# A change to a kernel

A Trainium2 kernel in Tile. Each change is traced through the code before it is run; then its result is given, and at the end why.

## The inputs

From the reference program:

~~~python
D_MODEL = 2048
BATCH = 1
SEQ = 256
DEPTH = 1
D_FF = 5632
GLA_HEADS = 4
GLA_DK = 128
GLA_DV = 256
GLA_CHUNK = 64
GLA_GATE_RANK = 16
GLA_GATE_NORMALIZER = 16.0
MOBA_HEADS = 8
MOBA_HEAD_DIM = 128
MOBA_BLOCK = 256
MOBA_TOPK = 3
MOBA_QUERY_CHUNK = 16
ALIBI_MAX_BIAS = 8.0
NORM_EPS = 1e-6
GLA_QK_WIDTH = GLA_HEADS * GLA_DK
GLA_V_WIDTH = GLA_HEADS * GLA_DV
MOBA_WIDTH = MOBA_HEADS * MOBA_HEAD_DIM
MIX_WIDTH = GLA_V_WIDTH + MOBA_WIDTH
IN_SIZES = (GLA_QK_WIDTH, GLA_QK_WIDTH, GLA_V_WIDTH, GLA_V_WIDTH, GLA_GATE_RANK, MOBA_WIDTH, MOBA_WIDTH, MOBA_WIDTH)
IN_WIDTH = 2 * GLA_QK_WIDTH + 2 * GLA_V_WIDTH + GLA_GATE_RANK + 3 * MOBA_WIDTH
kernel_name = "hybrid_gla_moba_macaron_layer"
_drawn_inputs = setup_inputs
def setup_inputs(seed: int = 0) -> dict:
    key = jax.random.key(seed)
    ks = jax.random.split(key, 18)
    L = DEPTH
    def normal(k, shape, fan_in):
        return jax.random.normal(k, shape, jnp.float32) * (fan_in ** -0.5)
    def gain(k, shape):
        return 1.0 + 0.05 * jax.random.normal(k, shape, jnp.float32)
    return {
        "x": jax.random.normal(ks[0], (BATCH, SEQ, D_MODEL), jnp.float32),
        "ffn1_pre_norm": gain(ks[1], (L, D_MODEL)),
        "ffn1_w_gate": normal(ks[2], (L, D_MODEL, D_FF), D_MODEL),
        "ffn1_w_up": normal(ks[3], (L, D_MODEL, D_FF), D_MODEL),
        "ffn1_w_down": normal(ks[4], (L, D_FF, D_MODEL), D_FF),
        "ffn1_post_norm": gain(ks[5], (L, D_MODEL)),
        "mix_pre_norm": gain(ks[6], (L, D_MODEL)),
        "w_in": normal(ks[7], (L, D_MODEL, IN_WIDTH), D_MODEL),
        "gla_w_decay_up": normal(ks[8], (L, GLA_GATE_RANK, GLA_QK_WIDTH), GLA_GATE_RANK),
        "gla_b_decay": 0.05 * jax.random.normal(ks[9], (L, GLA_QK_WIDTH), jnp.float32),
        "gla_out_norm": gain(ks[10], (L, GLA_DV)),
        "w_out": normal(ks[11], (L, MIX_WIDTH, D_MODEL), MIX_WIDTH),
        "mix_post_norm": gain(ks[12], (L, D_MODEL)),
        "ffn2_pre_norm": gain(ks[13], (L, D_MODEL)),
        "ffn2_w_gate": normal(ks[14], (L, D_MODEL, D_FF), D_MODEL),
        "ffn2_w_up": normal(ks[15], (L, D_MODEL, D_FF), D_MODEL),
        "ffn2_w_down": normal(ks[16], (L, D_FF, D_MODEL), D_FF),
        "ffn2_post_norm": gain(ks[17], (L, D_MODEL)),
    }
def setup_inputs(seed=0):
    import zlib
    import numpy as np
    out = dict(_drawn_inputs(seed))
    spreads = {}
    factors = {'gla_b_decay': 4.357, 'ffn2_post_norm': 3.577}
    for name, (base, spread) in spreads.items():
        noise = np.random.default_rng([zlib.crc32(name.encode()), seed]).standard_normal(out[name].shape)
        drawn = base * np.exp(spread * noise) if base else spread * noise
        out[name] = jnp.asarray(drawn.astype(out[name].dtype))
    for name, factor in factors.items():
        out[name] = (out[name] * factor).astype(out[name].dtype)
    return out
~~~

## The kernel

This version passes the check below.

~~~python
from collections import deque
from contextlib import ExitStack
import numpy as np
import concourse.bass as bass
import concourse.tile as tile
from concourse import mybir
from concourse._compat import with_exitstack
F32 = mybir.dt.float32
F32R = mybir.dt.float32r
AF = mybir.ActivationFunctionType
ALU = mybir.AluOpType
AX = mybir.AxisListType
PSUM = bass.MemoryType.PSUM
P = 128
D = 2048
KT = D // P
S = 256
NT = S // P
FF = 5632
NB = FF // 512
EPS = 1e-6
HG, DK, DV = 4, 128, 256
HM, HD = 8, 128
CH = 64
RANK = 16
GATE_NORM = 16.0
LEVELS = (1, 2, 4, 8, 16, 32, 64)
NL = len(LEVELS) + 1
NEG = -1.0e30
RAW = 5
RING = 8
NQ = 2
LEAD = 4
IZ = 5
DOWN_FFN = ((0, 8), (8, 16), (16, 24), (24, 32), (32, 42), (42, 44))
DOWN_MIX = ((0, 14), (14, 16))
FFN = [("up", 0, ()), ("up", 1, ()), ("up", 2, ())]
for _g in range(4):
    for _i, _ms in enumerate(((0, 1), (2, 3))):
        FFN += [("down", _g, _ms), ("up", 3 + 2 * _g + _i, ())]
FFN += [("down", 4, range(4)), ("down", 5, range(4))]
UNIT = [("q", 0), ("s", 4), ("s", 12), ("s", 5), ("s", 13), ("q", 1), ("s", 6), ("s", 14), ("s", 7), ("s", 15)]
@with_exitstack
def layer(ctx, tc, xT, x, wn, wpo, cst, msk, bdec, wup, wglr, gu1, dn1, win, wo, gu2, dn2, out):
    nc = tc.nc
    V, A, T, SY = nc.vector, nc.scalar, nc.tensor, nc.sync
    const = ctx.enter_context(tc.tile_pool(name="const", bufs=1))
    ring = ctx.enter_context(tc.tile_pool(name="ring", bufs=1))
    big = ctx.enter_context(tc.tile_pool(name="big", bufs=1))
    small = ctx.enter_context(tc.tile_pool(name="small", bufs=2))
    ps = ctx.enter_context(tc.tile_pool(name="ps", bufs=4, space=PSUM))
    source, forms = [], []
    def plan(src):
        forms.append(("w", len(source)))
        source.append(src)
    def plan_quad(w11, w12, w22, w21):
        forms.extend((kind, len(source)) for kind in ("w11", "t1", "t3", "w22", "t2", "w21", "t4"))
        source.extend((w11, w12, w22, w21))
    def plan_down(w, g, ms):
        n = w.shape[0] // 4
        a, b = g
        for m in ms:
            for i in range(a // 2, b // 2):
                plan(w[m * n + i])
    def plan_up(gu, b):
        gu = gu[b * 16:b * 16 + 16]
        if b == 0:
            for i in range(16):
                plan(gu[i])
            return
        for kind, i in UNIT:
            if kind == "q":
                plan_quad(gu[i], gu[8 + i], gu[8 + NQ + i], gu[NQ + i])
            else:
                plan(gu[i])
    def plan_ffn(gu, dn):
        for kind, i, ms in FFN:
            if kind == "up":
                plan_up(gu, i)
            else:
                plan_down(dn, DOWN_FFN[i], ms)
    plan_ffn(gu1, dn1)
    for i in range(96):
        plan(win[i])
    for g in DOWN_MIX:
        plan_down(wo, g, range(4))
    plan_ffn(gu2, dn2)
    raws, ready, sums = [], [], []
    read, used, freed = [0], [0], [0]
    sum_pool = [None]
    def load(cuts=1):
        i = len(raws)
        n = source[i].shape[-1]
        raw = ring.tile([P, 1024], F32, name="raw", bufs=RAW)
        w = n // cuts
        for c in range(0, n, w):
            SY.dma_start(raw[:, c:c + w], source[i][:, c:c + w])
        raws.append(raw)
    def split(w, cuts=1):
        hi = ring.tile([P, 1024], F32R, name="whi", bufs=RING)
        lo = ring.tile([P, 1024], F32R, name="wlo", bufs=RING)
        n = 1024 // cuts
        for c in range(0, 1024, n):
            c = slice(c, c + n)
            A.activation(hi[:, c], w[:, c], AF.Copy)
            V.tensor_tensor(lo[:, c], w[:, c], hi[:, c].bitcast(F32), ALU.subtract)
        ready.append((hi, lo))
    def added(name, a, b):
        t = sum_pool[0].tile([P, 1024], F32, name=name, tag="sum", bufs=2)
        V.tensor_tensor(t, a, b, ALU.add)
        sums.append(t)
    NEEDS = {"w": 1, "w11": 2, "t1": 3, "t3": 3, "w22": 3, "t2": 3, "w21": 4, "t4": 4}
    ENDS = {"w": 1, "w11": 1, "t1": 1, "t3": 2, "w22": 3, "t2": 3, "w21": 4, "t4": 4}
    def can_prep():
        i = len(ready)
        if i >= len(forms) or i - freed[0] >= RING:
            return False
        kind, r = forms[i]
        return len(raws) >= r + NEEDS[kind] and (kind[0] != "t" and kind != "w11" or sum_pool[0] is not None)
    def prep(cuts=1):
        kind, r = forms[len(ready)]
        w = raws[r:r + 4]
        if kind == "w" or kind == "w11":
            if kind == "w11":
                added("t1", w[0], w[1])
            split(w[0], cuts)
        elif kind == "t1":
            added("t2", sums[-1], w[2])
            split(sums[-2])
        elif kind == "t3":
            added("t3", w[1], w[2])
            split(sums[-1])
        elif kind == "w22":
            split(w[2])
        elif kind == "t2":
            split(sums[-2])
        elif kind == "w21":
            V.tensor_tensor(sums[-2], sums[-2], w[3], ALU.add)
            split(w[3])
        else:
            split(sums[-2])
        read[0] = r + ENDS[kind]
    def ahead():
        more = True
        while more:
            more = False
            while len(raws) < min(len(source), read[0] + RAW):
                load()
            if can_prep():
                prep()
                more = True
    def take():
        i = used[0]
        used[0] += 1
        ahead()
        got, ready[i] = ready[i], None
        return got
    def done():
        freed[0] += 1
        ahead()
    side = deque()
    def step():
        while side:
            try:
                return next(side[0])
            except StopIteration:
                side.popleft()
    def idle(n):
        for _ in range(n):
            yield
    def flush():
        while side:
            step()
    def warm(x):
        A.activation(small.tile([P, 1], F32, name="warm"), x, AF.Sqrt)
    eps = const.tile([P, 1], F32, name="eps")
    V.memset(eps, EPS)
    warm(eps)
    wns = const.tile([P, 50], F32, name="wns")
    SY.dma_start(wns, wn)
    wpre = [wns[:, i * KT:(i + 1) * KT] for i in range(3)]
    wgla = wns[:, 48:50]
    h = big.tile([P, NT, D], F32, name="h")
    xh = big.tile([P, KT, 2 * S], F32R, name="xh")
    f = big.tile([P, 4, NT, 512], F32, name="f")
    cs = const.tile([P, 256], F32, name="cs")
    ident, ones = cs[:, 0:128], cs[:, 128:256]
    def post_weight(wpost, i, scale, half):
        n = D // 2
        SY.dma_start(wpost, bass.AP(tensor=wpo.tensor, offset=wpo.offset + i * D + half * n, ap=[[0, P], [1, n]]))
        if scale != 1.0:
            A.activation(wpost, wpost, AF.Copy, scale=scale)
    def pt():
        return ps.tile([P, 2, 512], F32, name="pt")
    def refined(root, v):
        w = root.shape[-1]
        t = lambda name: small.tile([P, w], F32, name=name + str(w), bufs=4)
        r0, a, rc = t("rs_r"), t("rs_a"), t("rs_c")
        V.reciprocal(r0, root)
        V.tensor_tensor(a, r0, r0, ALU.mult)
        V.tensor_tensor(a, a, v, ALU.mult)
        V.scalar_tensor_tensor(rc, a, 1.5, r0, op0=ALU.add, op1=ALU.mult)
        return rc
    def rstd_tok(parts, n):
        t = lambda name: small.tile([P, 1], F32, name=name, bufs=4)
        ss, s, v = t("rt_q"), t("rt_s"), t("rt_v")
        V.tensor_reduce(ss, parts, AX.X, ALU.add)
        A.activation(s, ss, AF.Sqrt, bias=eps, scale=1.0 / n)
        V.tensor_scalar(v, ss, -0.5 / n, -0.5 * EPS, op0=ALU.mult, op1=ALU.add)
        return refined(s, v)
    def row_of(cols):
        p = pt()
        row = p[:, 0, 0:len(cols) * P]
        for j, c in enumerate(cols):
            T.matmul(row[:, j * P:(j + 1) * P], c.to_broadcast([P, P]), ident, start=True, stop=True)
        return row
    def rstd(groups, n):
        w = len(groups) * NT
        p = pt()
        col = p[:, 0, 0:w]
        for j in range(w):
            parts = groups[j // NT]
            c = slice(j % NT * P, (j % NT + 1) * P)
            for i, q in enumerate(parts):
                T.matmul(p[:, 0, j:j + 1], q[:, c], ones[:, 0:1], start=i == 0, stop=i == len(parts) - 1)
        s = small.tile([P, w], F32, name="rs_s")
        v = small.tile([P, w], F32, name="rs_v")
        A.activation(s, col, AF.Sqrt, bias=eps, scale=1.0 / n)
        V.tensor_scalar(v, col, -0.5 / n, -0.5 * EPS, op0=ALU.mult, op1=ALU.add)
        rc = refined(s, v)
        return row_of([rc[:, j:j + 1] for j in range(w)])
    def rb(r, n):
        return r[:, None, :].to_broadcast([P, n, S])
    def mm4(p2, hi, lo, k0, first, last):
        hv, lv = (x.rearrange("p (k c) -> p k c", k=2) for x in (hi, lo))
        for k in range(2):
            a = xh[:, k0 + k, :]
            for j in range(4):
                o = p2[j // 2][:, j % 2]
                c = slice(j * P, (j + 1) * P)
                T.matmul(o, hv[:, k, c], a, start=first and k == 0, stop=False)
                T.matmul(o[:, S:], lv[:, k, c], a[:, 0:S], start=False, stop=last and k == 1)
    def xrhs(k):
        return xh[:, k, :]
    def mmt(o, t, slot, ks, first, last, lhs):
        hv, lv = (x.rearrange("p (k c) -> p k c", k=2) for x in slot)
        for i, k in enumerate(ks):
            a = lhs(k)
            hi, lo = a[:, t * P:(t + 1) * P], a[:, S + t * P:S + (t + 1) * P]
            T.matmul(o, hi, hv[:, i], start=first and i == 0, stop=False)
            T.matmul(o, hi, lv[:, i], start=False, stop=False)
            T.matmul(o, lo, hv[:, i], start=False, stop=last and i == 1)
    def total(dst, p, tmp):
        b = tmp.tile([P, 2, S], F32, name="tb")
        A.activation(b, p[:, :, S:], AF.Copy)
        V.tensor_tensor(dst, p[:, :, 0:S], b, ALU.add)
    def columns(p, late=None):
        n0 = 0
        if late is not None:
            lead = []
            for t in range(NT):
                late.chunk(t, 0)
                late.chunk(t, 1)
                for i in range(LEAD):
                    if t == 0:
                        lead.append(take())
                    mmt(p[:, t], t, lead[i], (2 * i, 2 * i + 1), i == 0, False, xrhs)
                    if t == 0 and i == 1:
                        late.update(1)
                    if t == 1:
                        done()
            for t in range(NT):
                late.chunk(t, 2)
                late.chunk(t, 3)
            n0 = LEAD
        for i in range(n0, 8):
            slot = take()
            for t in range(NT):
                mmt(p[:, t], t, slot, (2 * i, 2 * i + 1), i == 0, i == 7, xrhs)
            done()
            step()
    ss = [small.tile([P, 4], F32, name="ss%d" % t) for t in range(NT)]
    def down(g, ms, lhs):
        a, b = g
        n = (b - a) // 2
        for m in ms:
            p = pt()
            for i in range(n):
                slot = take()
                for t in range(NT):
                    mmt(p[:, t], t, slot, (a + 2 * i, a + 2 * i + 1), i == 0, i == n - 1, lhs)
                done()
                step()
            if a == 0:
                A.activation(f[:, m], p, AF.Copy)
            else:
                V.tensor_tensor(f[:, m], f[:, m], p, ALU.add)
    def down_last(g, lhs, wpost, fin):
        a, b = g
        n = (b - a) // 2
        warm(eps)
        slots = []
        for t in range(NT):
            for m in range(4):
                p = pt()[:, t]
                for i in range(n):
                    if t == 0:
                        slots.append(take())
                    mmt(p, t, slots[m * n + i], (a + 2 * i, a + 2 * i + 1), i == 0, i == n - 1, lhs)
                    if t == 1:
                        done()
                d = f[:, m, t]
                V.tensor_tensor(d, d, p, ALU.add)
                A.activation(p, d, AF.Square, accum_out=ss[t][:, m:m + 1])
                V.tensor_tensor(d, d, wpost[m // 2][:, m % 2], ALU.mult)
            fin(t, ss[t])
    class Late:
        def __init__(self, w):
            self.w = w
            self.hs = [small.tile([P, 4], F32, name="hs%d" % t) for t in range(NT)]
            self.rc = [None] * NT
            self.r = {}
            self.p = {}
            self.rr = None
        def after(self, t, ss):
            self.r[t] = rstd_tok(ss, D)
            if t == 0:
                self.update(0)
        def update(self, t):
            for m in range(4):
                c = h[:, t, m * 512:(m + 1) * 512]
                V.scalar_tensor_tensor(c, f[:, m, t], self.r[t], c, op0=ALU.mult, op1=ALU.add)
                A.activation(f[:, m, t], c, AF.Square, accum_out=self.hs[t][:, m:m + 1])
            self.rc[t] = rstd_tok(self.hs[t], D)
        def chunk(self, t, c):
            if c % 2 == 0:
                self.p[t] = pt()
            p = self.p[t][:, c % 2]
            for j in range(4):
                k = 4 * c + j
                T.transpose(p[:, j * P:(j + 1) * P], h[:, t, k * P:(k + 1) * P], ident)
            for j in range(4):
                k, w = 4 * c + j, self.w[:, 4 * c + j:4 * c + j + 1]
                self.split(k, t * P, P, p[:, j * P:(j + 1) * P], w)
        def split(self, k, c0, n, src, w):
            hi, lo = xh[:, k, c0:c0 + n], xh[:, k, S + c0:S + c0 + n]
            A.activation(hi, src, AF.Copy, scale=w)
            V.scalar_tensor_tensor(lo, src, w, hi.bitcast(F32), op0=ALU.mult, op1=ALU.subtract)
        def row(self):
            if self.rr is None:
                self.rr = small.tile([P, S], F32, name="rr")
                A.activation(self.rr, row_of(self.rc), AF.Copy)
            return self.rr
    def ffn(late, first, post, scale, fin):
        with ExitStack() as es:
            fp = es.enter_context(tc.tile_pool(name="ffn", bufs=1))
            sum_pool[0] = fp
            acts = {}
            rho = small.tile([P, 1], F32, name="rho")
            mix = fp.tile([P, 2, 4, 2 * NQ, P], F32R, name="mix", tag="mix")
            def mixed():
                while None in late.rc:
                    yield
                V.reciprocal(rho, late.rc[0])
                V.tensor_tensor(rho, rho, late.rc[1], ALU.mult)
                row = small.tile([P, P], F32, name="rrow", bufs=1)
                A.activation(row, row_of([rho]), AF.Copy)
                yield
                v = f.rearrange("p m t c -> p (m t c)").rearrange("p (k s) -> p k s", s=S)
                for k in range(0, 4 * NQ, 4):
                    c = v[:, k:k + 4]
                    V.tensor_tensor(c, xh[:, k:k + 4, 0:S].bitcast(F32), xh[:, k:k + 4, S:].bitcast(F32), ALU.add)
                    yield
                    V.tensor_tensor(c[:, :, P:], c[:, :, P:], row[:, None, :].to_broadcast([P, 4, P]), ALU.mult)
                    yield
                k0, k1 = slice(0, 2 * NQ), slice(2 * NQ, 4 * NQ)
                x11, x12, x21, x22 = v[:, k0, 0:P], v[:, k1, 0:P], v[:, k0, P:], v[:, k1, P:]
                m = v[:, 4 * NQ:8 * NQ].rearrange("p k s -> p (k s)").rearrange("p (n k s) -> p n k s", n=4, s=P)
                V.tensor_tensor(m[:, 0], x22, x21, ALU.subtract)
                V.scalar_tensor_tensor(m[:, 1], m[:, 0], -1.0, x11, op0=ALU.mult, op1=ALU.subtract)
                yield
                V.tensor_tensor(m[:, 2], x11, x21, ALU.subtract)
                V.tensor_tensor(m[:, 3], x12, m[:, 1], ALU.add)
                for i in range(0, 4, 2):
                    yield
                    A.activation(mix[:, 0, i:i + 2], m[:, i:i + 2], AF.Copy)
                    V.tensor_tensor(mix[:, 1, i:i + 2], m[:, i:i + 2], mix[:, 0, i:i + 2].bitcast(F32), ALU.subtract)
            def mlhs(i):
                return lambda k: mix[:, :, i, k]
            def xlhs(half, t):
                return lambda k: xh[:, 2 * NQ * half + k].rearrange("p (a s) -> p a s", a=2)[:, :, t * P:(t + 1) * P]
            def product(o, slot, q, lhs, first, last):
                hv, lv = (x.rearrange("p (k c) -> p k c", k=2) for x in slot)
                for i in range(2):
                    a = lhs(2 * q + i)
                    T.matmul(o, a[:, 0], hv[:, i], start=first and i == 0, stop=False)
                    T.matmul(o, a[:, 0], lv[:, i], start=False, stop=False)
                    T.matmul(o, a[:, 1], hv[:, i], start=False, stop=last and i == 1)
            def unit(b):
                p16, p57, p23, q4e = pt(), pt(), pt(), pt()
                into = {"w11": (p16[:, 0], xlhs(0, 0)), "t1": (p57[:, 0], mlhs(0)), "t3": (p57[:, 1], mlhs(2)),
                        "t2": (p16[:, 1], mlhs(1)), "w22": (p23[:, 1], mlhs(3)), "w21": (p23[:, 0], xlhs(1, 0)),
                        "t4": (q4e[:, 0], xlhs(1, 1))}
                s = fp.tile([P, NT, 512], F32, name="fs", bufs=2)
                u = fp.tile([P, NT, 512], F32, name="fu")
                nq, ns = 0, 0
                for kind, i in UNIT:
                    if kind == "q":
                        nq += 1
                        for _ in range(7):
                            name = forms[used[0]][0]
                            o, lhs = into[name]
                            alone = name in ("w11", "t1", "t3", "t2")
                            product(o, take(), i, lhs, nq == 1, alone and nq == NQ)
                            done()
                        if nq == NQ:
                            A.activation(s[:, 0], p16[:, 0], AF.Copy)
                            V.tensor_tensor(s[:, 1], p16[:, 1], s[:, 0], ALU.add)
                            V.tensor_tensor(u[:, 0], p57[:, 0], s[:, 1], ALU.add)
                            V.tensor_tensor(s[:, 1], p57[:, 1], s[:, 1], ALU.add)
                            V.tensor_tensor(u[:, 1], p57[:, 1], u[:, 0], ALU.add)
                    else:
                        ns += 1
                        slot = take()
                        j, k = i // 8, 2 * (i % 8)
                        end = ns > 2 * (8 - 2 * NQ) - 2
                        mmt(p23[:, j], 0, slot, (k, k + 1), False, end, xrhs)
                        mmt(q4e[:, j], 1, slot, (k, k + 1), j == 1 and ns == 2, end, xrhs)
                        done()
                        if nq == NQ:
                            step()
                V.tensor_tensor(s[:, 0], p23[:, 0], s[:, 0], ALU.add)
                V.tensor_tensor(u[:, 0], p23[:, 1], u[:, 0], ALU.subtract)
                V.scalar_tensor_tensor(s[:, 1], q4e[:, 0], rho, s[:, 1], op0=ALU.mult, op1=ALU.add)
                V.scalar_tensor_tensor(u[:, 1], q4e[:, 1], rho, u[:, 1], op0=ALU.mult, op1=ALU.subtract)
                A.activation(s, s, AF.Silu, scale=late.rc[0])
                V.scalar_tensor_tensor(s, u, late.rc[0], s, op0=ALU.mult, op1=ALU.mult)
                side.append(turned(b, s))
            def up(b):
                g2 = pt()
                columns(g2, late if b == 0 and not first else None)
                while None in late.rc:
                    step()
                s = fp.tile([P, NT, 512], F32, name="fs", bufs=2)
                for t in range(NT):
                    A.activation(s[:, t], g2[:, t], AF.Silu, scale=late.rc[t])
                u2 = pt()
                side.append(mixed())
                columns(u2)
                for t in range(NT):
                    V.scalar_tensor_tensor(s[:, t], u2[:, t], late.rc[t], s[:, t], op0=ALU.mult, op1=ALU.mult)
                flush()
                side.append(turned(b, s))
            def turned(b, s):
                yield
                p = pt()
                for j in range(4):
                    for t in range(NT):
                        T.transpose(p[:, j // 2, j % 2 * S + t * P:j % 2 * S + (t + 1) * P],
                                    s[:, t, j * P:(j + 1) * P], ident)
                src = p.rearrange("p a (j s) -> p (a j) s", s=S)
                a = fp.tile([P, 4, 2 * S], F32R, name="act", bufs=3)
                A.activation(a[:, :, 0:S], src, AF.Copy)
                V.tensor_tensor(a[:, :, S:], src, a[:, :, 0:S].bitcast(F32), ALU.subtract)
                acts[b] = a
                yield
            def arhs(k):
                return acts[k // 4][:, k % 4, :]
            for kind, i, ms in FFN:
                if kind == "down" and i < 5:
                    down(DOWN_FFN[i], ms, arhs)
                elif kind == "down":
                    down_last(DOWN_FFN[i], arhs, wpost, fin)
                else:
                    (up if i == 0 else unit)(i)
                if kind == "up" and i == 10:
                    both = fp.tile([P, 2, 4, 2 * NQ, P], F32, name="wpost", tag="mix")
                    both = both.rearrange("p a b c s -> p (a b c s)")
                    wpost = [both[:, h * 1024:h * 1024 + 1024].rearrange("p (m c) -> p m c", m=2) for h in range(2)]
                    for i in range(2):
                        post_weight(wpost[i], post, scale, i)
            sum_pool[0] = None
    def write_out(t, ss):
        r = rstd_tok(ss, D)
        for m in range(4):
            c = h[:, t, m * 512:(m + 1) * 512]
            V.scalar_tensor_tensor(c, f[:, m, t], r, c, op0=ALU.mult, op1=ALU.add)
            (SY if m % 2 == 0 else A).dma_start(out[t * P:(t + 1) * P, m * 512:(m + 1) * 512], c)
    late = Late(wpre[0])
    with tc.tile_pool(name="first", bufs=1) as first:
        hT = first.tile([P, KT, S], F32, name="hT")
        for k in range(0, KT, 2):
            SY.dma_start(hT[:, k:k + 2, :], xT[:, k:k + 2, :])
            if k in (0, 2, 4, 6, 10):
                load(2 if k == 0 else 1)
                prep(2 if k == 0 else 1)
        SY.dma_start(cs, cst[:, 0:256])
        for k in range(KT):
            late.split(k, 0, S, hT[:, k], late.w[:, k:k + 1])
    def first_norm():
        for t in range(NT):
            SY.dma_start(h[:, t], x[t * P:(t + 1) * P, :])
            yield
        for t in range(NT):
            for m in range(4):
                A.activation(f[:, m, t], h[:, t, m * 512:(m + 1) * 512], AF.Square, accum_out=late.hs[t][:, m:m + 1])
            late.rc[t] = rstd_tok(late.hs[t], D)
            yield
    side.append(first_norm())
    mixer_in = Late(wpre[1])
    ffn(late, True, 0, 0.5, mixer_in.after)
    with ExitStack() as es:
        mp = es.enter_context(tc.tile_pool(name="mix", bufs=1))
        tmp = es.enter_context(tc.tile_pool(name="mixt", bufs=2))
        late = mixer_in
        cm = mp.tile([P, 512], F32, name="cm")
        ms = mp.tile([P, NL, P], F32, name="ms")
        bd = mp.tile([P, HG * DK], F32, name="bd")
        wu = mp.tile([2 * RANK, HG * DK], F32, name="wu")
        gr = mp.tile([P, KT, RANK], F32, name="gr")
        gw = mp.tile([P, KT, 2 * RANK], F32R, name="gw")
        cum, bias = cm[:, 0:128], cm[:, 128:512]
        SY.dma_start(gr.rearrange("p k c -> p (k c)"), wglr)
        SY.dma_start(bd, bass.AP(tensor=bdec.tensor, offset=bdec.offset, ap=[[0, P], [1, HG * DK]]))
        SY.dma_start(wu, wup)
        SY.dma_start(cm, cst[:, 256:768])
        SY.dma_start(ms, msk)
        def quad(name):
            return mp.tile([P, 4, S], F32, name=name, tag="quad", bufs=4)
        def lvl(name):
            return mp.tile([P, HG, S], F32, name=name, tag="lv", bufs=3)
        def long(name):
            return mp.tile([P, HG, S], F32, name=name, tag="long", bufs=1)
        def flat(x, b):
            return x.rearrange("p h s -> p (h s)").rearrange("p (n b) -> p n b", b=b)
        def block_t(name, scale, act=None, every=None):
            p2 = (pt(), pt())
            for hc in range(8):
                hi, lo = take()
                mm4(p2, hi, lo, 2 * hc, hc == 0, hc == 7)
                done()
                step()
                if every is not None:
                    every(hc)
            q = quad(name)
            ts = [tmp.tile([P, 2, S], F32, name="bt") for _ in range(2)]
            for t, p in zip(ts, p2):
                total(t, p, tmp)
            side.append(scaled(q, ts, scale, act))
            return q
        def scaled(q, ts, scale, act):
            for j, t in enumerate(ts):
                d = q[:, 2 * j:2 * j + 2, :]
                V.scalar_tensor_tensor(d, t, scale, rb(late.row(), 2), op0=ALU.mult, op1=ALU.mult)
                if act is not None:
                    A.activation(d, d, act)
            yield
        def block_v(n, late_=None):
            p = pt()
            columns(p, late_)
            v = f[:, n]
            for t in range(NT):
                A.activation(v[:, t], p[:, t], AF.Copy, scale=late.rc[t])
            return v
        gv = [block_v(0, late), block_v(1)]
        gq = block_t("gq", DK ** -0.5)
        p = pt()[:, 0]
        A.activation(gw[:, :, 0:RANK], gr, AF.Copy)
        V.tensor_tensor(gw[:, :, RANK:], gr, gw[:, :, 0:RANK].bitcast(F32), ALU.subtract)
        for k in range(KT):
            T.matmul(p[:2 * RANK], gw[:, k], xh[:, k, :], start=k == 0, stop=k == KT - 1)
        gl = mp.tile([2 * RANK, S], F32, name="gl")
        A.activation(gl, p[:2 * RANK, S:], AF.Copy)
        V.tensor_tensor(gl, p[:2 * RANK, 0:S], gl, ALU.add)
        G = long("G")
        def tok(x):
            return x.rearrange("p h s -> p (h s)").rearrange("p (t c) -> p t c", t=NT)
        def decays():
            V.tensor_tensor(gl, gl, late.row()[:2 * RANK], ALU.mult)
            yield
            pz = pt()
            for t in range(NT):
                T.matmul(pz[:, t], gl[:, t * P:(t + 1) * P], wu, start=True, stop=True)
            z, e = tok(lvl("z")), tok(lvl("e"))
            V.tensor_tensor(z, pz, bd[:, None, :].to_broadcast([P, NT, HG * DK]), ALU.add)
            A.activation(e, z, AF.Abs)
            A.activation(e, e, AF.Exp, scale=-1.0)
            A.activation(e, e, AF.Ln, bias=1.0)
            V.scalar_tensor_tensor(z, z, 0.0, e, op0=ALU.min, op1=ALU.subtract)
            yield from idle(IZ)
            pg = pt().rearrange("p a b -> p (a b)").rearrange("p (h s) -> p h s", h=HG)
            for hd in range(HG):
                for t in range(NT):
                    T.matmul(pg[:, hd, t * P:(t + 1) * P], z[:, t, hd * DK:(hd + 1) * DK], cum, start=True, stop=True)
            A.activation(G, pg, AF.Copy)
        side.append(decays())
        gk = block_t("gk", 1.0)
        st = [mp.tile([P, HG, P], F32, name="st%d" % i) for i in range(3)]
        def decayed(s, dd):
            A.activation(dd, dd, AF.Exp)
            for half, src in enumerate((gk, gq)):
                c = slice(half * s, (half + 1) * s)
                V.tensor_tensor(flat(dd, 2 * s)[:, :, c], flat(src, 2 * s)[:, :, c], flat(dd, 2 * s)[:, :, c], ALU.mult)
            return dd
        def own():
            p = pt()
            pv = p.rearrange("p t (h c) -> p t h c", h=HG)
            for t in range(NT):
                c = slice(t * P, (t + 1) * P)
                for hd in range(HG):
                    T.matmul(pv[:, t, hd], gk[:, hd, c], gq[:, hd, c], start=True, stop=True)
            for t in range(NT):
                V.tensor_tensor(st[t], pv[:, t], ident[:, None, :].to_broadcast([P, HG, P]), ALU.mult)
        def level(s):
            dd = lvl("dd")
            gb, db = flat(G, 2 * s), flat(dd, 2 * s)
            ref = gb[:, :, s - 1:s].to_broadcast([P, HG * S // (2 * s), s])
            if s < CH:
                V.tensor_tensor(db[:, :, s:], gb[:, :, s:], ref, ALU.subtract)
            else:
                V.tensor_copy(db[:, :, s:], gb[:, :, s:])
            V.tensor_tensor(db[:, :, :s], ref, gb[:, :, :s], ALU.subtract)
            return decayed(s, dd)
        def level_scores(i, s, m):
            p = pt()
            half = P // 2
            for t in range(NT):
                c = slice(t * P, (t + 1) * P)
                for hd in range(HG):
                    q = m[:, hd, c].rearrange("p (n b) -> p n b", b=2 * s)[:, :, s:]
                    T.matmul(p[:, t, hd * half:(hd + 1) * half], m[:, hd, c], q, start=True, stop=True)
            mk = ms[:, i, :].bitcast(mybir.dt.int32).rearrange("p (n b) -> p n b", b=2 * s)[:, :, s:]
            n = P // (2 * s)
            for t in range(NT):
                V.copy_predicated(st[t].rearrange("p h (n b) -> p h n b", b=2 * s)[:, :, :, s:],
                                  mk[:, None].to_broadcast([P, HG, n, s]),
                                  p[:, t, 0:HG * half].rearrange("p (h n b) -> p h n b", h=HG, b=s))
        def cross():
            dd = lvl("dd")
            c = [slice(i * CH, (i + 1) * CH) for i in range(4)]
            def last(i):
                return G[:, :, (i + 1) * CH - 1:(i + 1) * CH].to_broadcast([P, HG, CH])
            V.tensor_tensor(dd[:, :, c[0]], last(0), G[:, :, c[0]], ALU.subtract)
            V.tensor_tensor(dd[:, :, c[0]], dd[:, :, c[0]], last(1), ALU.add)
            V.tensor_tensor(dd[:, :, c[1]], last(1), G[:, :, c[1]], ALU.subtract)
            V.tensor_copy(dd[:, :, c[2]], G[:, :, c[2]])
            V.tensor_tensor(dd[:, :, c[3]], G[:, :, c[3]], last(2), ALU.add)
            return decayed(P, dd)
        def cross_scores(m):
            p = pt()[:, 0].rearrange("p (h c) -> p h c", h=HG)
            for hd in range(HG):
                T.matmul(p[:, hd], m[:, hd, 0:P], m[:, hd, P:S], start=True, stop=True)
            A.activation(st[2], p, AF.Copy)
        def gla_scores():
            m = level(LEVELS[0])
            yield from idle(2)
            own()
            for i, s in enumerate(LEVELS):
                m2 = level(LEVELS[i + 1]) if i + 1 < len(LEVELS) else cross()
                level_scores(i, s, m)
                m = m2
                yield from idle(2)
            cross_scores(m)
        def gla_out(j):
            p = pt()
            for a in range(2):
                for e_ in range(2):
                    c = slice(a * DV + e_ * P, a * DV + (e_ + 1) * P)
                    o = p[:, a, e_ * S:(e_ + 1) * S]
                    hd = 2 * j + a
                    T.matmul(o[:, 0:P], gv[j][:, 0, c], st[0][:, hd], start=True, stop=True)
                    T.matmul(o[:, P:S], gv[j][:, 0, c], st[2][:, hd], start=True, stop=False)
                    T.matmul(o[:, P:S], gv[j][:, 1, c], st[1][:, hd], start=False, stop=True)
            go.append(lvl("go"))
            o = go[j]
            A.activation(o, p.rearrange("p a (e s) -> p (a e) s", e=2), AF.Copy)
            yield from idle(2)
            sq = []
            for a in range(2):
                sq.append(tmp.tile([P, 2, S], F32, name="sqo", tag="bt"))
                A.activation(sq[a], o[:, 2 * a:2 * a + 2], AF.Square)
            row = rstd([[x[:, 0], x[:, 1]] for x in sq], DV)
            for i in range(4):
                V.scalar_tensor_tensor(o[:, i], o[:, i], wgla[:, i % 2:i % 2 + 1],
                                       row[:, i // 2 * S:(i // 2 + 1) * S], op0=ALU.mult, op1=ALU.mult)
            yield
        def moba_scores(q, k, h0, lgs):
            p = pt()
            lg = tmp.tile([P, 2, 384], F32, name="lg")
            lgs.append(lg)
            for a in range(2):
                T.matmul(p[:, a, 0:128], q[:, h0 % 4 + a, 0:P], k[:, h0 % 4 + a, 0:P], start=True, stop=True)
                T.matmul(p[:, a, 128:384], q[:, h0 % 4 + a, P:S], k[:, h0 % 4 + a, 0:S], start=True, stop=True)
                V.scalar_tensor_tensor(lg[:, a], bias, 2.0 ** -(h0 + a + 1), p[:, a, 0:384], op0=ALU.mult, op1=ALU.add)
            yield from idle(2)
            sm = tmp.tile([P, 2, 2, 2], F32, name="sm")
            qs = (slice(0, 128), slice(128, 384))
            for t in range(NT):
                V.tensor_reduce(sm[:, 0, t, :], lg[:, :, qs[t]], AX.X, ALU.max, negate=True)
            for a in range(2):
                for t in range(NT):
                    A.activation(lg[:, a, qs[t]], lg[:, a, qs[t]], AF.Exp, bias=sm[:, 0, t, a:a + 1],
                                 accum_out=sm[:, 1, t, a:a + 1])
            V.reciprocal(sm[:, 1], sm[:, 1])
            for a in range(2):
                for t in range(NT):
                    V.tensor_scalar(lg[:, a, qs[t]], lg[:, a, qs[t]], sm[:, 1, t, a:a + 1], None, op0=ALU.mult)
            yield from idle(2)
        def moba_out(lgs, i, v, o, h0):
            lg = lgs[i]
            p = pt()
            for a in range(2):
                for j in range(3):
                    T.transpose(p[:, a, j * P:(j + 1) * P], lg[:, a, j * P:(j + 1) * P], ident)
            w = tmp.tile([P, 2, 384], F32, name="pw", bufs=1)
            A.activation(w, p[:, :, 0:384], AF.Copy)
            yield from idle(2)
            p = pt()
            for a in range(2):
                c = slice((h0 % 4 + a) * HD, (h0 % 4 + a + 1) * HD)
                T.matmul(p[:, a, 0:S], v[:, 0, c], w[:, a, 0:S], start=True, stop=False)
                T.matmul(p[:, a, P:S], v[:, 1, c], w[:, a, S:384], start=False, stop=True)
            A.activation(o[:, h0 % 4:h0 % 4 + 2, :], p[:, :, 0:S], AF.Copy)
            yield from idle(2)
        side.append(gla_scores())
        go, mo = [], []
        for j in range(2):
            side.append(gla_out(j))
        for half in range(2):
            h0 = 4 * half
            mq = block_t("mq", HD ** -0.5)
            mk = block_t("mk", 1.0)
            lgs = []
            for i in range(2):
                side.append(moba_scores(mq, mk, h0 + 2 * i, lgs))
            mv = block_v(2 + half)
            mo.append(lvl("mo") if half == 0 else long("mo"))
            for i in range(2):
                side.append(moba_out(lgs, i, mv, mo[half], h0 + 2 * i))
        def whole(kt, src):
            A.activation(xh[:, kt, 0:S], src, AF.Copy)
            V.tensor_tensor(xh[:, kt, S:], src, xh[:, kt, 0:S].bitcast(F32), ALU.subtract)
        def moba_rows(hc):
            if hc >= 4:
                for kt in (2 * hc - 8, 2 * hc - 7):
                    whole(kt, mo[kt // 4][:, kt % 4])
        g = block_t("g", 1.0, AF.Silu)
        flush()
        V.tensor_tensor(go[0], go[0], g, ALU.mult)
        g = block_t("g", 1.0, AF.Silu, moba_rows)
        flush()
        V.tensor_tensor(go[1], go[1], g, ALU.mult)
        for i in range(8):
            whole(8 + i, go[i // 4][:, i % 4])
        wpost = [quad("wpost%d" % i).rearrange("p (m j) s -> p m (j s)", m=2) for i in range(2)]
        for i in range(2):
            post_weight(wpost[i], 1, 1.0, i)
        ffn2_in = Late(wpre[2])
        down(DOWN_MIX[0], range(4), xrhs)
        down_last(DOWN_MIX[1], xrhs, wpost, ffn2_in.after)
    ffn(ffn2_in, False, 2, 0.5, write_out)
def _halves(w, cols):
    k, n = w.shape
    return w.reshape(k // 256, 2, P, n // cols, cols).transpose(3, 0, 2, 1, 4)
def _constants():
    i = np.arange(P)
    c = np.zeros((P, 768), np.float32)
    c[:, 0:128] = np.eye(P)
    c[:, 128:256] = 1.0
    same = (i[:, None] // CH) == (i[None, :] // CH)
    c[:, 256:384] = np.where((i[:, None] <= i[None, :]) & same, 1.0 / GATE_NORM, 0.0)
    c[:, 384:512] = np.where(i[None, :] <= i[:, None], i[None, :] - i[:, None], NEG)
    c[:, 512:640] = i[None, :] - i[:, None] - P
    c[:, 640:768] = c[:, 384:512]
    m = np.zeros((P, NL, P), np.float32)
    for n, s in enumerate(LEVELS):
        j, q = i[:, None], i[None, :]
        m[:, n] = (j // (2 * s) == q // (2 * s)) & (j % (2 * s) < s) & (q % (2 * s) >= s)
    m[:, NL - 1] = np.eye(P)
    return c, m
def _lay_out(x, ffn1_pre_norm, ffn1_w_gate, ffn1_w_up, ffn1_w_down, ffn1_post_norm, mix_pre_norm, w_in,
             gla_w_decay_up, gla_b_decay, gla_out_norm, w_out, mix_post_norm, ffn2_pre_norm, ffn2_w_gate,
             ffn2_w_up, ffn2_w_down, ffn2_post_norm):
    a = {}
    a["xT"] = x[0].T.reshape(KT, P, S).transpose(1, 0, 2)
    a["x"] = x[0]
    col = lambda w: w.reshape(-1, P).T
    a["wn"] = np.concatenate([col(w[0]) for w in (ffn1_pre_norm, mix_pre_norm, ffn2_pre_norm, gla_out_norm)], axis=1)
    a["wpo"] = np.concatenate([ffn1_post_norm, mix_post_norm, ffn2_post_norm])
    a["cst"], a["msk"] = _constants()
    a["bdec"] = gla_b_decay[0]
    a["wup"] = np.concatenate([gla_w_decay_up[0], gla_w_decay_up[0]])
    for n, (g, u, d) in (("1", (ffn1_w_gate, ffn1_w_up, ffn1_w_down)), ("2", (ffn2_w_gate, ffn2_w_up, ffn2_w_down))):
        a["gu" + n] = np.stack([_halves(g[0], 512), _halves(u[0], 512)], axis=1).reshape(-1, P, 1024)
        a["dn" + n] = _halves(d[0], 512).reshape(-1, P, 1024)
    w = w_in[0]
    o = np.cumsum([0, HG * DK, HG * DK, HG * DV, HG * DV, RANK, HM * HD, HM * HD, HM * HD])
    a["wglr"] = w[:, o[4]:o[5]].reshape(KT, P, RANK).transpose(1, 0, 2).reshape(P, KT * RANK)
    starts = [o[2], o[2] + 512, o[0], o[1], o[5], o[6], o[7], o[5] + 512, o[6] + 512, o[7] + 512, o[3], o[3] + 512]
    a["win"] = np.concatenate([_halves(w[:, s:s + 512], 512).reshape(-1, P, 1024) for s in starts])
    a["wo"] = _halves(np.concatenate([w_out[0][1024:], w_out[0][:1024]]), 512).reshape(-1, P, 1024)
    return {k: np.ascontiguousarray(v) for k, v in a.items()}
_ORDER = ["xT", "x", "wn", "wpo", "cst", "msk", "bdec", "wup", "wglr", "gu1", "dn1", "win", "wo", "gu2", "dn2"]
def kernel(**inputs):
    import concourse.bacc as bacc
    from concourse.bass_utils import run_bass_kernel_spmd
    arrays = _lay_out(**{k: np.asarray(v) for k, v in inputs.items()})
    nc = bacc.Bacc("TRN2", target_bir_lowering=False, num_devices=1, dynamic_dma_scratch_size=1024)
    args = [nc.dram_tensor("in_" + n, arrays[n].shape, mybir.dt.from_np(arrays[n].dtype), kind="ExternalInput").ap()
            for n in _ORDER]
    args.append(nc.dram_tensor("out_0", (S, D), F32, kind="ExternalOutput").ap())
    with tile.TileContext(nc) as tc:
        layer(tc, *args)
    r = run_bass_kernel_spmd(nc, [{"in_" + n: arrays[n] for n in _ORDER}], core_ids=[0])
    return np.ascontiguousarray(r.results[0]["out_0"])[None]
~~~

## The check

Each version is built for the chip and then run in the instruction-level simulator with its race detector on. The run must end, and the outputs must be finite and agree with the reference within bounds. A version can fail by a data race, a semaphore race, a deadlock, NaN or inf, wrong values, a read of memory that it has not written, or a refusal by the build. The simulator fills memory that was never written with NaN and refuses most reads of bytes that still belong to an earlier tile. Tile gives a tile its slot at its first write; tiles of one tag take their slots in the order in which the code first writes them, while other ready work may be reordered; a deadlock over slots is found when the kernel is built.

## Change 1, to the kernel above

~~~diff
--- before.py
+++ after.py
@@ -30,15 +30,16 @@
 RAW = 5
 RING = 8
 NQ = 2
-LEAD = 4
+LEAD = 8
 IZ = 5
-DOWN_FFN = ((0, 8), (8, 16), (16, 24), (24, 32), (32, 42), (42, 44))
-DOWN_MIX = ((0, 14), (14, 16))
+DOWN_FFN = ((0, 8), (8, 16), (16, 24), (24, 32), (32, 40), (40, 44))
+DOWN_MIX = ((0, 12), (12, 16))
 FFN = [("up", 0, ()), ("up", 1, ()), ("up", 2, ())]
 for _g in range(4):
     for _i, _ms in enumerate(((0, 1), (2, 3))):
         FFN += [("down", _g, _ms), ("up", 3 + 2 * _g + _i, ())]
 FFN += [("down", 4, range(4)), ("down", 5, range(4))]
+UNIT1 = [("s", 4), ("s", 12), ("s", 5), ("s", 13), ("s", 6), ("s", 14), ("q", 0), ("q", 1), ("s", 7), ("s", 15)]
 UNIT = [("q", 0), ("s", 4), ("s", 12), ("s", 5), ("s", 13), ("q", 1), ("s", 6), ("s", 14), ("s", 7), ("s", 15)]
 @with_exitstack
 def layer(ctx, tc, xT, x, wn, wpo, cst, msk, bdec, wup, wglr, gu1, dn1, win, wo, gu2, dn2, out):
@@ -68,7 +69,7 @@
             for i in range(16):
                 plan(gu[i])
             return
-        for kind, i in UNIT:
+        for kind, i in UNIT1 if b == 1 else UNIT:
             if kind == "q":
                 plan_quad(gu[i], gu[8 + i], gu[8 + NQ + i], gu[NQ + i])
             else:
@@ -264,14 +265,13 @@
                 for i in range(LEAD):
                     if t == 0:
                         lead.append(take())
-                    mmt(p[:, t], t, lead[i], (2 * i, 2 * i + 1), i == 0, False, xrhs)
-                    if t == 0 and i == 1:
+                    mmt(p[:, t], t, lead[i], (2 * i, 2 * i + 1), i == 0, i == 7, xrhs)
+                    if i in (0, 2):
+                        late.chunk(t, 2 + i // 2)
+                    if t == 0 and i == 2:
                         late.update(1)
                     if t == 1:
                         done()
-            for t in range(NT):
-                late.chunk(t, 2)
-                late.chunk(t, 3)
             n0 = LEAD
         for i in range(n0, 8):
             slot = take()
@@ -295,7 +295,7 @@
                 A.activation(f[:, m], p, AF.Copy)
             else:
                 V.tensor_tensor(f[:, m], f[:, m], p, ALU.add)
-    def down_last(g, lhs, wpost, fin):
+    def down_last(g, lhs, wpost, sq, fin):
         a, b = g
         n = (b - a) // 2
         warm(eps)
@@ -311,7 +311,7 @@
                         done()
                 d = f[:, m, t]
                 V.tensor_tensor(d, d, p, ALU.add)
-                A.activation(p, d, AF.Square, accum_out=ss[t][:, m:m + 1])
+                A.activation(sq, d, AF.Square, accum_out=ss[t][:, m:m + 1])
                 V.tensor_tensor(d, d, wpost[m // 2][:, m % 2], ALU.mult)
             fin(t, ss[t])
     class Late:
@@ -404,14 +404,19 @@
                 s = fp.tile([P, NT, 512], F32, name="fs", bufs=2)
                 u = fp.tile([P, NT, 512], F32, name="fu")
                 nq, ns = 0, 0
-                for kind, i in UNIT:
+                begun = set()
+                def first(name):
+                    new = name not in begun
+                    begun.add(name)
+                    return new
+                for kind, i in UNIT1 if b == 1 else UNIT:
                     if kind == "q":
                         nq += 1
                         for _ in range(7):
                             name = forms[used[0]][0]
                             o, lhs = into[name]
                             alone = name in ("w11", "t1", "t3", "t2")
-                            product(o, take(), i, lhs, nq == 1, alone and nq == NQ)
+                            product(o, take(), i, lhs, first(name), alone and nq == NQ)
                             done()
                         if nq == NQ:
                             A.activation(s[:, 0], p16[:, 0], AF.Copy)
@@ -424,8 +429,8 @@
                         slot = take()
                         j, k = i // 8, 2 * (i % 8)
                         end = ns > 2 * (8 - 2 * NQ) - 2
-                        mmt(p23[:, j], 0, slot, (k, k + 1), False, end, xrhs)
-                        mmt(q4e[:, j], 1, slot, (k, k + 1), j == 1 and ns == 2, end, xrhs)
+                        mmt(p23[:, j], 0, slot, (k, k + 1), first(("w21", "w22")[j]), end, xrhs)
+                        mmt(q4e[:, j], 1, slot, (k, k + 1), first(("t4", "e")[j]), end, xrhs)
                         done()
                         if nq == NQ:
                             step()
@@ -452,7 +457,7 @@
                 flush()
                 side.append(turned(b, s))
             def turned(b, s):
-                yield
+                yield from idle(3)
                 p = pt()
                 for j in range(4):
                     for t in range(NT):
@@ -470,7 +475,7 @@
                 if kind == "down" and i < 5:
                     down(DOWN_FFN[i], ms, arhs)
                 elif kind == "down":
-                    down_last(DOWN_FFN[i], arhs, wpost, fin)
+                    down_last(DOWN_FFN[i], arhs, wpost, fp.tile([P, NT, 512], F32, name="fu")[:, 0], fin)
                 else:
                     (up if i == 0 else unit)(i)
                 if kind == "up" and i == 10:
@@ -757,7 +762,8 @@
             post_weight(wpost[i], 1, 1.0, i)
         ffn2_in = Late(wpre[2])
         down(DOWN_MIX[0], range(4), xrhs)
-        down_last(DOWN_MIX[1], xrhs, wpost, ffn2_in.after)
+        sq = tmp.tile([P, 2, S], F32, name="tb").rearrange("p a s -> p (a s)")
+        down_last(DOWN_MIX[1], xrhs, wpost, sq, ffn2_in.after)
     ffn(ffn2_in, False, 2, 0.5, write_out)
 def _halves(w, cols):
     k, n = w.shape
~~~

### Trace

1. The diff, hunk by hunk.
 - `LEAD = 8`: all eight column slots are taken before the second token tile. `DOWN_FFN` and `DOWN_MIX` end in groups of 4 k-tiles.
 - `UNIT1`: six plain slots, then both quads, then two plain slots, for block 1 only. It is used in `plan_up` and in `unit`.
 - `columns`: chunks 2 and 3 move inside the lead loop, and `update(1)` moves to i == 2.
 - `down_last`: the square goes to `sq` (SBUF) instead of PSUM `p`. The FFN passes an "fu" tile, the mixer a "tb" tile.
 - `unit`: start flags come from `first(name)`.
 - `turned`: one `yield` becomes `yield from idle(3)`. This touches tags "fs" (bufs=2), "act" (bufs=3) and "pt" (bufs=4).

2. Can `LEAD = 8` overrun the ring? `can_prep` stops at `i - freed[0] >= RING` with RING 8. On entry freed equals used, say u. Takes u..u+7 need ready up to u+7, and u+7-u = 7 is below 8. At t == 1 each `mmt` is followed by `done()`, so slot u+8 is prepared after the last reader of slot u. Raws advance with `read[0] + RAW`. Exactly eight slots fit. `range(8, 8)` is empty, and stop comes at i == 7. This is sound.

3. Chunk order in `columns`. For t = 0: chunks 0 and 1, then matmul i=0 (k 0,1), chunk 2 (k 8..11), i=1, i=2, chunk 3 (k 12..15), `update(1)`, then i=3. Matmul i=4 reads k 8,9, already written. For t = 1, chunk(1,0) follows `update(1)`, which rewrote h[:,1], and chunks 2 and 3 again precede i=4. `self.p[t]` is drawn anew at even c, so chunk 3 uses the tile of chunk 2. No read precedes its write.

4. `down_last` with (40,44): n = 2, so 4*2 = 8 slots are taken during t = 0, which equals RING. The mixer's (12,16) gives the same count. In (32,40), k//4 is 8 and 9, and (40,44) reads acts[10]. `down(4)` supplies 16 steps, enough for turned(10).

5. The `sq` operand: ScalarE writes [P,512] F32 to SBUF. "fu" has bufs=1, and its previous holder, u of unit 10, is last read in unit 10. "tb" is 2*256 = 512 columns. Both are legal.

6. Start flags in `unit`. For UNIT1, ("s",4) has j=0: `first("w21")` is true for p23[:,0] and `first("t4")` for q4e[:,0]. ("s",12) starts w22 and "e". The later quads find those names begun and pass start=False; w11, t1, t3 and t2 start at the first quad. For UNIT, w21, w22 and t4 start in the first quad and "e" at ("s",12), as before. `end` is true at ns 7 and 8, the last write of each region. Back-to-back quads also keep the "sum" slots in order: t1' takes the slot of t2, whose last reader, the t4 split, precedes it. The local `first` shadows the flag only inside `unit`; `up` still sees the parameter.

7. When does turned(0) now run its transposes? `up(0)` ends with `flush()` and then `side.append(turned(b, s))`, so side = [turned0].
 - Unit 1 steps only in the s branch and only `if nq == NQ`. In UNIT1 the six leading s entries have nq = 0. After both quads come ("s",7) and ("s",15): two steps, so turned0 has yielded twice. turned1 is appended.
 - Unit 2 uses UNIT: q0, four s with nq = 1 (no step), q1, then four s with steps. Step 1: turned0 yields its third. Step 2: turned0 does its transposes. Step 3: pop, turned1 first yield. Step 4: turned1 second yield.

8. Are the acts there in time? In down(0), m=0: i=0 reads acts[0], then a step (turned1, third yield). i=1 reads acts[0], then a step does turned1's work. i=2 reads acts[1], which now exists. No KeyError; it arrives exactly in time.

9. Does the "fs" tag survive that delay? It has two slots: s0 from `up(0)`, s1 from unit 1. s2 is first written in unit 2 at `A.activation(s[:, 0], p16[:, 0], AF.Copy)`, right after q1 and before unit 2's first step. The readers of s0 include `T.transpose(..., s[:, t, ...], ident)` in turned0, traced at unit 2's second step. So s2 must wait for s0, whose last reader is later in the code. That alone need not be fatal, since other ready work may be moved ahead. The question becomes whether those transposes can be ready.

10. The transposes write `p = pt()`, tag "pt", four slots. In unit 2 the first writes, in order, are p16 (w11), p57 (t1), p23 (w22) and q4e (t4), all in q0. turned0's `p` is first written after all four, so it is the fifth and needs one of them released; earlier holders from unit 1 have already yielded their slots to these four.
 - p16 is read by the writes of s[:,0] and s[:,1], both into s2.
 - p57 is read by `V.tensor_tensor(u[:, 0], p57[:, 0], s[:, 1], ALU.add)` and the next lines, which need s2.
 - p23 is read by `V.tensor_tensor(s[:, 0], p23[:, 0], s[:, 0], ALU.add)`, which needs s2.
 - q4e is read into s[:,1] with s[:,1] as input, which needs s2.
 None can be released before s2 has its slot.

11. The ring therefore closes: s2 waits for s0; s0 waits for turned0's transposes; those wait for a PSUM slot; every PSUM slot waits for s2. Reordering cannot help, because tiles of one tag keep their order of first write. Could s1 free its slot instead? Its readers are turned1's transposes, traced later still, in down(0), with a still later "pt" tile. No.

12. Did the earlier code avoid this? It had four steps in unit 1 and one leading yield: step 2 of unit 1 ran turned0's transposes, before any write of s2. The two edits, `idle(3)` and UNIT1's two stepping entries, remove that. In later blocks a down of two m values gives eight steps between units, so turned(b) finishes first; only blocks 0 to 2 are hit.

13. Weighing: the lead loop, start flags, square target and group bounds hold. The fault met first is the slot cycle in unit 2 of the first FFN, fixed by the order of code and independent of data or timing. The forecast is a deadlock over slots, found when the kernel is built.

Verdict before the run: it deadlocks (chance of passing: 4 in 100).

### Result

The version deadlocked.

~~~text
DeadlockException: Deadlock detected!
Tile wpost_5161 (needed by I-5162, InstDMACopy from kernel.py::191) is waiting for a slot of tag 'mix' of pool 'ffn' (bufs=1); all of that tag's slots are held by mix_169.
Tile fs_883 (needed by I-1126, InstActivation from kernel.py::422) is waiting for a slot of tag 'fs' (without tag= or offset=, a tile's tag is its name) of pool 'ffn' (bufs=2); all of that tag's slots are held by fs_379, fs_553.
Tile pt_1167 (needed by I-1168, InstMatmult from kernel.py::464) is waiting for a slot of tag 'pt' (without tag= or offset=, a tile's tag is its name) of pool 'ps' (bufs=4); all of that tag's slots are held by pt_879, pt_880, pt_881, pt_882.
Tile whi_1236 (needed by I-1238, InstActivation from kernel.py::106) is waiting for a slot of tag 'whi' (without tag= or offset=, a tile's tag is its name) of pool 'ring' (bufs=8); all of that tag's slots are held by whi_1084, whi_1096, whi_1108, whi_1120, whi_1143, whi_1161, whi_1191, whi_1209.
Tile t3_1284 (needed by I-1285, InstTensorTensor from kernel.py::111) is waiting for a slot of tag 'sum' of pool 'ffn' (bufs=2); all of that tag's slots are held by t1_1234, t2_1254.
Tile raw_1240 (needed by I-1241, InstDMACopy from kernel.py::98) is waiting for a slot of tag 'raw' (without tag= or offset=, a tile's tag is its name) of pool 'ring' (bufs=5); all of that tag's slots are held by raw_1124, raw_1147, raw_1165, raw_1195, raw_1213.
If the tiles on a line above must be live at the same time, raise bufs= for their tag or give some of them another tag.
  line 818, in kernel: with tile.TileContext(nc) as tc:
~~~

## Trying a fix

Steps 7 and 9 to 11 hold. fs_883 is s2, waiting at line 422 on fs_379 and fs_553; pt_1167 is turned0's tile at line 464, waiting on pt_879 to pt_882. `yield from idle(3)` must shrink to one yield for block 0, whose unit offers two steps.

~~~diff
--- before.py
+++ after.py
@@ -458,5 +458,5 @@
                 side.append(turned(b, s))
             def turned(b, s):
-                yield from idle(3)
+                yield from idle(3 if b else 1)
                 p = pt()
                 for j in range(4):
~~~

Unit 1's second step now traces turned0's transposes before s2 is written, with p16 and p57 already read, so "fs" and "pt" can advance. turned1 spends three yields and transposes at unit 2's fourth step, before down(0) needs acts[1]. Later blocks have enough steps in the downs. No space is added. What remains is a hidden slot or race fault in the longer lead or the eight-slot `down_last`; both recount as sound. Chance of passing: 88 in 100.

The patched version passed the check.

The pass confirms that one leading yield for block 0 opens the slot cycle; no chip ran the patched version. It cures the fault and gives up only block 0's longer delay; blocks from 1 on keep `idle(3)`. Two phrases in the try are wrong. In "block 0, whose unit offers two steps", block 0 runs in `up`; the two steps are unit 1's. And "must shrink to one yield" is too strict: one is the most that those two steps allow, and by the same count no leading yield would also put the transposes before `s2` (not run).

## Why change 1 failed

The rule that decides is that tiles of one tag are first written in code order. A reader that must free a slot cannot be rescued by reordering when its own output tile needs a slot whose holders can be released only after the tile that waits for the first slot is written. The rule comes from the stated slot order, and the message shows both waits. In the starting kernel, a single `yield` and unit 1's four steps placed block 0's transposes before unit 2's first write of `s`.

On a chip. The build stops while the instructions are being ordered, so no program exists and nothing reaches a chip.

The trace in hindsight. Steps 7 and 9 to 11 decided it, and they hold when recounted. Step 8's count also holds: in the failing version turned(1) transposes just before `down` reads acts[1]. In step 12 both edits are indeed needed: the patched version passes with `UNIT1` and one yield for block 0, while `UNIT` with `idle(3)` would reach the transposes at unit 1's fourth step (not run).

One reason in step 6 is not pinned by the code: "t1' takes the slot of t2". The slot of t3 is released earlier, by the split in form t3, so either slot can serve. The conclusion stands. The patched version keeps the lead loop, start flags, `sq` and group bounds, so it bears those closures out in the simulator.

To carry over. When a change delays a queued generator or removes steps that advance it, count the steps up to the first write that needs each slot it must free. Then check whether the tile it needs itself waits on that same write.
